# A change to a kernel

A Trainium2 kernel in raw Bass. Each change is traced through the code before it is run; then its result is given, and at the end why.

## The inputs

From the reference program:

~~~python
D_MODEL = 1024
BATCH = 1
SEQ = 512
DEPTH = 1
MLA_HEADS = 8
MLA_NOPE = 64
MLA_ROPE = 32
MLA_V = 64
MLA_Q_LORA = 512
MLA_KV_LORA = 256
DIL_HEADS = 8
DIL_HEAD_DIM = 64
DIL_PATTERNS = ((128, 1), (512, 4), (2048, 16))
DIL_WIDTH = DIL_HEADS * DIL_HEAD_DIM
MIX_WIDTH = MLA_HEADS * MLA_V + DIL_WIDTH
IN_COLS = MLA_Q_LORA + MLA_KV_LORA + MLA_ROPE + 3 * DIL_WIDTH
SPLITS = (MLA_Q_LORA,
          MLA_Q_LORA + MLA_KV_LORA,
          MLA_Q_LORA + MLA_KV_LORA + MLA_ROPE,
          MLA_Q_LORA + MLA_KV_LORA + MLA_ROPE + DIL_WIDTH,
          MLA_Q_LORA + MLA_KV_LORA + MLA_ROPE + 2 * DIL_WIDTH)
D_FF = 2816
CONV_WIDTH = 3
ROPE_THETA = 10000.0
EPS = 1e-6
Q_BLOCK = 128
NEG_INF = -1e30
DEPTH_2 = 2
MIX_WIDTH_2 = D_MODEL
DA_WIDTH = MIX_WIDTH_2 // 2
SC_WIDTH = MIX_WIDTH_2 // 4
LRU_WIDTH = MIX_WIDTH_2 - DA_WIDTH - SC_WIDTH
DA_HEAD_DIM = 64
DA_HEADS = DA_WIDTH // (2 * DA_HEAD_DIM)
NUM_BUCKETS = 32
MAX_DISTANCE = 128
SUBLN_EPS = 1e-5
SC_KERNEL = 3
def setup_inputs(seed=0):
    out = dict(first_inputs(seed))
    for name, value in second_inputs(seed + 1).items():
        if name != "x":
            out[name + "_2"] = value
    return out
def setup_inputs(seed=0):
    import zlib
    import numpy as np
    out = dict(_drawn_inputs(seed))
    spreads = {}
    factors = {'g_mix_norm': 5.883,
     'g_q_lat': 8.0,
     'g_kv_lat': 3.434,
     'g_mla_q_nope': 8.0,
     'g_mla_q_pe': 8.0,
     'g_mla_k_nope': 8.0,
     'g_mla_k_pe': 8.0,
     'g_dil_q': 8.0,
     'g_dil_k': 8.0,
     'b_conv': 4.054,
     'ffn1_norm_2': 4.244,
     'lam_k1_2': 5.199,
     'lam_k2_2': 8.0,
     'subln_gain_2': 20.081,
     'lru_conv_b_2': 113.392,
     'lru_ba_2': 200.0,
     'lru_bx_2': 200.0,
     'ffn2_norm_2': 6.284,
     'final_norm_2': 20.871,
     'lru_wa_2': 28.008,
     'lru_lambda_2': 25.312,
     'lru_conv_w_2': 8.0,
     'lru_wx_2': 8.0}
    for name, (base, spread) in spreads.items():
        noise = np.random.default_rng([zlib.crc32(name.encode()), seed]).standard_normal(out[name].shape)
        drawn = base * np.exp(spread * noise) if base else spread * noise
        out[name] = __import__('jax').numpy.asarray(drawn.astype(out[name].dtype))
    for name, factor in factors.items():
        out[name] = (out[name] * factor).astype(out[name].dtype)
    return out
~~~

## The kernel

This version passes the check below. Parts that the changes do not touch are left out, as marked.

~~~python
from contextlib import ExitStack
import math
import numpy as np
import concourse.bass as bass
from concourse import mybir
from concourse.alu_op_type import AluOpType as ALU
ACT = mybir.ActivationFunctionType
F32 = mybir.dt.float32
F32R = mybir.dt.float32r
I32 = mybir.dt.int32
P = 128
S = 512
# ... lines 13 to 68 left out
    at, n = {}, 0
# ... lines 70 to 72 left out
        at[name] = n
        n += w
    return at, n
def layer_plan():
    at, n = {}, 0
    for name, w in (("ffn1", 8), ("mix", 8), ("ffn2", 8), ("next", 8), ("subln", 1), ("sc_w", 6), ("lru_w", 8),
                    ("lru_b", 2), ("lambda", 2), ("ba", 2), ("bx", 2), ("lam", 4), ("lam_init", 1),
                    ("sub_scale", 1)):
        at[name] = n
# ... lines 82 to 95 left out
LOG_EXP = "natural_log_exp_and_others"
# ... lines 97 to 113 left out
    def at(self, *step):
        if not self.built:
            return None, 0
        kind, v = self.value[step]
        return self.sems[kind], v
# ... lines 119 to 123 left out
def build(nc, wstream, ada_in, x_in, pos_in, cols_in, layer_in, const_in, strip_in, bucket_in, rel_in, lru_in, y_out):
    scratch = nc.dram_tensor("bias_by_distance", (8, 640), F32, kind="Internal").ap()
    strips_dram = nc.dram_tensor("bias_strips", (8, P, S), F32, kind="Internal").ap()
    with ExitStack() as ctx:
        sig = Signals(nc, ctx)
        inc, land, at = sig.inc, sig.land, sig.at
        top = [-(-nc.sbuf_base // 64) * 64]
        def place(name, shape, dt=F32, where=None):
            if where is None:
                where = top[0]
                top[0] += -(-int(np.prod(shape[1:])) * 4 // 32) * 32
                assert top[0] <= nc.sbuf_usable_end, name
# ... lines 136 to 142 left out
        big = top[0]
# ... lines 144 to 192 left out
        vtok2 = region("vtok2", 34.5, [P, 4, P])
# ... lines 194 to 209 left out
        def ffn_gain(f, j):
            if f == "c":
                return col("ffn1_0", j)
            return lcol(int(f[1]), "mix" if f[0] == "1" else "next", j)
# ... lines 214 to 243 left out
        def pe_program(pe):
# ... lines 245 to 249 left out
            def unit(u, banks, inputs, parts, order=range(DT), width=P):
                pe.wait_ge(*at("lo", u))
                for kt in order:
                    if inputs:
                        pe.wait_ge(*at(*inputs(kt)))
                    for m in range(2):
                        hi, lo = parts(kt)
                        ins = mm3(bank(banks[m]), u % 2, kt * 2 + m, P, hi, lo, kt == order[0], kt == order[-1])
# ... lines 258 to 366 left out
            def turn(t):
                tile, rows, by, _, _ = source(t)
                n = TURNED.index(t)
                pe.wait_ge(*at("tile", t))
                if t == "pe":
                    pe.wait_ge(*at("turn_by"))
                    pe.wait_ge(*at("lat_lo", "q", 2))
                elif t[0] == "q":
                    pe.wait_ge(*(at("sin", before(TURNED, t, 2)) if n >= 2 else at("lat_lo", "q", 3)))
                b = 6 if t[0] == "z" else 6 + n % 2
                pe.matmul(bank(b, rows), turn_by[by][0:rows, 0:rows], tile, start=True, stop=True).then_inc(*inc("turned_t", "turned_t", t))
            def scale(t, b, *free):
                for step in free:
# ... lines 380 to 399 left out
            for n, t in enumerate(PROJECTED):
                if n + 1 < len(PROJECTED):
                    product(PROJECTED[n + 1])
                if t in TURNED:
                    turn(t)
# ... lines 405 to 417 left out
            def head_scores(h, *free):
                for step in free:
# ... lines 420 to 429 left out
                if h > 0:
                    pe.wait_ge(*at("top", h - 1))
# ... lines 432 to 435 left out
                ins.then_inc(*inc("scores", "scores", h))
            def head_values(h):
                pe.wait_ge(*(at("values_ok", h // 2) if h < 8 else at("tile", ("z", 8 + (h - 8) // 2))))
                pe.wait_ge(*(at("turned", h - 1, 1) if h else at("tile", ("v", 3))))
# ... lines 440 to 442 left out
                ins.then_inc(*inc("values", "values", h))
            def head_turn(h):
                pe.wait_ge(*at("prob", h))
                for b in range(3):
                    if b == 2:
                        pe.wait_ge(*at("turned", h, 0))
                    elif b == 1 and h % 2 == 0:
                        pe.wait_ge(*at("vtok", h))
                    else:
                        pe.wait_ge(*(at("turned", h - 1, 2 - b) if h else at("head", ("k", 6))))
# ... lines 453 to 457 left out
                    ins.then_inc(*inc("turn", "turn", h, b))
            def head_mix(h, *free):
                lo = 64 * (h % 2)
                for step in free:
# ... lines 462 to 464 left out
                for j in (0, 1, 3, 2):
                    pe.wait_ge(*at("turned", h, KAT[j][0]))
                    ins = pe.matmul(ps[lo:lo + 64, 5, P * j:S], vtok[:, j, lo:lo + 64], PT[:, KAT[j][2]:KAT[j][2] + S - P * j],
                                    start=(j == 0), stop=(j == 2))
                ins.then_inc(*inc("mix", "mix", h))
            def z_half(j, half, b, *free):
# ... lines 471 to 473 left out
                for step in free:
# ... lines 475 to 484 left out
            for h in range(8):
                z_half(h, 0, 6, ("sin", ("z", h - 1) if h else ("q", 7)))
                pe.wait_ge(*at("top", h))
# ... lines 488 to 493 left out
                turn(("z", h))
# ... lines 495 to 521 left out
            def wo_rest(c, kts, *free):
                u = N_WO + 2 + c // 4
                pe.wait_ge(*at("lo", u))
                for step in free:
# ... lines 526 to 530 left out
            for h in range(8, HEADS):
                wo_part(h - 8)
                if h < 10:
                    pe.wait_ge(*at("top", h))
# ... lines 535 to 541 left out
                if h == HEADS - 1:
                    pe.wait_ge(*at("out_lo", 13))
                    for c in range(4):
                        wo_rest(c, (0, 1, 2), ("x_part", 7) if c == 3 else ("top", h))
# ... lines 546 to 551 left out
            for c in range(4, 8):
                wo_rest(c, range(4), {4: ("turned", HEADS - 1, 2), 5: ("turned", HEADS - 1, 1), 6: ("out_lo", HEADS - 1), 7: ("head", ("z", 7))}[c])
            pe.wait_ge(*at("added", "wo", DT - 1))
            total(6, "wo")
            def feed_forward(f, a_key, before, root):
# ... lines 557 to 567 left out
                for c in range(4):
                    banks = (2 * (c % 2), 2 * (c % 2) + 1)
# ... lines 570 to 574 left out
                    for part in range(3):
# ... lines 576 to 578 left out
                        for kt in range(n):
# ... lines 580 to 582 left out
                            for m in range(2):
                                ins = mm3(bank(banks[m]), u % 2, kt * 2 + m, P, hhi[:, t, :], hlo[:, t, :], t == 0, t == FT - 1)
                        ins.then_inc(*inc("unit", "unit", u))
            feed_forward("c", "conv", [("x_wo", 0), ("x_wo", 1), ("x_wo", 2), ("x_wo", 4)], False)
            def layer(l):
# ... lines 588 to 597 left out
                def quarter(n):
                    c, m, half = 2 + n // 4, n // 2 % 2, n % 2
                    u = in2[c]
                    if n % 4 == 0:
                        pe.wait_ge(*at("lo", u))
                    if n == 0:
                        pe.wait_ge(*at("total_read", f"in2{l}"))
                    if n % 2 == 0 and n >= 4:
                        pe.wait_ge(*at("z2", l, 2 * IN2_ORDER[c - 1] + m))
                    for kt in range(4 * half, 4 * half + 4):
                        ins = mm3(bank(6 + m), u % 2, kt * 2 + m, P, ahi[:, kt, :], alo[:, kt, :], kt == 0, kt == DT - 1)
                    if n % 4 == 3:
                        ins.then_inc(*inc("unit", "unit", u))
                    elif half:
                        ins.then_inc(*inc("tile_mm", "z2_mm", l, 2 * IN2_ORDER[c] + m))
                def scores(h, m):
                    lo = 64 * m
                    if m == 0:
                        pe.wait_ge(*at("z2", l, h))
                        pe.wait_ge(*at("z2", l, 4 + h))
                    if h == 0 and m == 0:
                        pe.wait_ge(*at("z2", l, 5))
                    else:
                        pe.wait_ge(*at("top2", l, *((h, 0) if m else (h - 1, 1))))
                    for i in Q_ORDER:
                        b, off, _ = QAT[i]
                        ins = pe.matmul(ps[:, b, off:off + P * (i + 1)], z2[lo:lo + 64, h, P * i:P * (i + 1)],
                                        z2[lo:lo + 64, 4 + h, 0:P * (i + 1)], start=True, stop=True)
                    ins.then_inc(*inc("scores", "scores2", l, h, m))
                def values(h, *free):
                    pe.wait_ge(*at("z2", l, 8 + h))
                    for step in free:
                        pe.wait_ge(*at(*step))
# ... lines 631 to 643 stand in the diff
                                    src, to = QAT[i][2] + P * j, KAT[j][1] + P * (i - j)
                                    ins = pe.transpose(ps[:, (3, 4, 3)[b], to:to + P], EE[h % 2][0][:, src:src + P], C("ident"))
                        ins.then_inc(*inc("turn", "turn2", l, h, b))
                def mix(h):
                    pe.wait_ge(*at("vtok2", l, h))
                    if h > 0:
                        pe.wait_ge(*at("mixed_lo", l, h - 1))
                    for i in range(4):
                        if i < 3:
                            pe.wait_ge(*at("turned2", l, h, i))
                        for j in range(i + 1):
                            src = KAT[j][2] + P * (i - j)
                            ins = pe.matmul(ps[:, 5, P * i:P * (i + 1)], PT2[:, src:src + P], vtok2[:, j, :], start=(j == 0), stop=(j == i))
                    ins.then_inc(*inc("mix", "mix2", l, h))
                def features(h):
                    pe.wait_ge(*at("otok", l, h))
                    for i in range(4):
                        ins = pe.transpose(ps[:, 5, P * i:P * (i + 1)], otok[:, P * i:P * (i + 1)], C("ident"))
                    ins.then_inc(*inc("features", "features", l, h))
                def lru_gates(f, *free):
                    pe.wait_ge(*at("lru_x", l, f))
                    pe.wait_ge(*at("bd", LAYERS - 1))
                    for step in free:
                        pe.wait_ge(*at(*step))
                    pe.matmul(bank(3), bd[l][:, f, :], W[0][:], start=True, stop=True).then_inc(*inc("gate_mm", "gate_mm", l, f, 0))
                    pe.matmul(bank(4), bd[l][:, 2 + f, :], W[0][:], start=True, stop=True).then_inc(*inc("gate_mm", "gate_mm", l, f, 1))
                def out_part(c):
                    u = UNIT[f"wout{l}", c // 4]
                    pe.wait_ge(*at("lo", u))
                    pe.wait_ge(*(at("x_part2", l, c - 2) if c >= 2 else at("z2", l, 20 + c)))
                    for kt in range(4):
                        if c == 0:
                            pe.wait_ge(*at("mixed_lo", l, 4 + kt))
                        ins = mm3(bank(6 + c % 2), u % 2, wo_block(c, kt), P, *mixed_parts(4 + kt), kt == 0, kt == 3)
                    ins.then_inc(*(inc("unit", "unit", u) if c % 4 == 3 else inc("tile_mm", "out_part", l, c)))
                def out_rest(c):
                    u = UNIT[f"wout{l}", 2 + c // 4]
                    pe.wait_ge(*at("lo", u))
                    if c >= 4:
                        pe.wait_ge(*at(f"x_wout{l}", c - 4))
                    for kt in range(4):
                        if c == 0:
                            pe.wait_ge(*at("mixed_lo", l, kt))
                        ins = mm3(bank(c % 4), u % 2, wo_block(c, kt), P, *mixed_parts(kt), kt == 0, kt == 3)
                    if c % 2:
                        ins.then_inc(*(inc("unit", "unit", u) if c % 4 == 3 else inc("tile_mm", "out_rest", l, c)))
                quarter(0)
                scores(0, 0)
                quarter(1)
                quarter(2)
                scores(0, 1)
                quarter(3)
# ... lines 696 to 737 stand in the diff
                lru_gates(1, ("vtok2", l, 2))
                quarter(28)
# ... lines 740 to 756 stand in the diff
                    out_rest(c)
                feed_forward(f"2{l}", f"2{l}", [(f"x_wout{l}", 4 + n) for n in range(4)], True)
            for l in range(LAYERS):
                layer(l)
            pe.wait_ge(*at("added", "end", DT - 1))
            total(6, "end")
        def act_program(act):
            def split(u):
                act.wait_ge(*at("raw", AT[UNITS[u]]))
                if u >= 2:
                    act.wait_ge(*at("unit", u - 2))
                act.activation(whi[u % 2][:], raw[AT[UNITS[u]] % 2][:], ACT.Copy).then_inc(*inc("hi", "hi", u))
            def root(b, key):
                act.wait_ge(*at("total", key))
                act.activation(rstd[:], bank(b), ACT.Sqrt, bias=EPS, scale=1.0 / D).then_inc(*inc("total_read", "total_read", key))
            def residual(name, gain, sum_key, banks_done, j0=0):
                for m in range(2):
                    j = j0 + m
                    act.wait_ge(*at(name, j))
                    if gain:
                        if j == 0 and banks_done:
                            act.wait_ge(*at(*banks_done))
                        act.activation(ahi[:, j, :], x[:, j, :], ACT.Copy, scale=gain(j)).then_inc(*inc("a_hi", "a_hi", sum_key, j))
                for m in range(2):
                    j = j0 + m
                    act.wait_ge(*(at("added", sum_key, j - 2) if j >= 2 else at("clear", sum_key)))
                    act.activation(sq[m][:], x[:, j, :], ACT.Square).then_inc(*inc("x_sq", "x_sq", sum_key, j))
            def modulated(key, g, sh):
                for j in range(DT):
                    act.wait_ge(*at("scaled", key, j))
# ... lines 787 to 806 left out
            for l in range(LAYERS):
                act.dma_start(bd[l][:], lru_in[l]).then_inc(*land("d_bd", "bd", l))
# ... lines 809 to 868 left out
            def z_out(j, b):
                u = UNIT["z", 6 + j - j % 2]
                act.wait_ge(*(at("unit", u) if j % 2 else at("z_mm", j)))
                if j < 8:
                    act.activation((zq if j < 4 else zk)[:, j % 4, :], bank(b), ACT.Copy)
                    squares(("z", j), P, b)
                else:
                    act.activation(zv[:, j - 8, :], bank(b), ACT.Copy).then_inc(*inc("tile", "tile", ("z", j)))
# ... lines 877 to 896 left out
            def head_exp(h):
                act.wait_ge(*at("top", h))
# ... lines 899 to 902 left out
                ins.then_inc(*inc("exp", "exp", h))
            def head_values(h):
                act.wait_ge(*at("values", h))
                if h:
                    act.wait_ge(*at("mix", h - 1))
                act.activation(vtok[:], ps[:, 4, :].rearrange("p (j d) -> p j d", j=4), ACT.Copy).then_inc(*inc("vtok", "vtok", h))
            def head_turned(h):
                if h >= 1:
                    act.wait_ge(*at("mix", h - 1))
                for b, w, to in ((0, 512, 0), (1, 512, 512), (2, 256, 1024)):
                    act.wait_ge(*at("turn", h, b))
                    act.activation(PT[:, to:to + w], ps[:, (3, 4, 3)[b], 0:w], ACT.Copy).then_inc(*inc("turned", "turned", h, b))
            def head_out(h):
                lo = 64 * (h % 2)
                act.wait_ge(*at("mix", h))
                out = mla_out[h // 2][0][lo:lo + 64, :] if h < 8 else ahi[lo:lo + 64, h // 2, :]
                act.activation(out, ps[lo:lo + 64, 5, :], ACT.Copy).then_inc(*inc("out_hi", "out_hi", h))
            head_values(0)
            head_exp(0)
            for h in range(8):
                if h % 2 == 0:
                    split(8 + h // 2)
                z_out(h, 6)
# ... lines 926 to 928 left out
                head_out(h)
# ... lines 930 to 933 left out
            z_out(8, 6)
            z_out(9, 0)
            split(13)
            head_values(8)
            z_out(10, 6)
            head_exp(8)
            z_out(11, 6)
            split(14)
            for h in range(8, HEADS):
# ... lines 943 to 949 left out
                head_out(h)
# ... lines 951 to 997 left out
            def layer(l):
# ... lines 999 to 1002 left out
                act.preload_act_table_set(LOG_EXP)
                split(k + 3)
                def exp(h, m):
                    act.wait_ge(*at("top2", l, h, m))
                    st, e = stat[2 * (h % 2) + m], EE[h % 2][m]
                    for i in Q_ORDER:
                        w = slice(QAT[i][2], QAT[i][2] + P * (i + 1))
                        ins = act.activation(e[:, w], e[:, w], ACT.Exp, bias=st[:, 4 + i:5 + i], accum_out=st[:, 8 + i:9 + i])
                    ins.then_inc(*inc("exp", "exp2", l, h, m))
                def values(h):
                    act.wait_ge(*at("values2", l, h))
                    if h > 0:
                        act.wait_ge(*at("mix2", l, h - 1))
                    act.activation(vtok2[:], ps[:, 4, :].rearrange("p (j d) -> p j d", j=4), ACT.Copy).then_inc(*inc("vtok", "vtok2", l, h))
                def turned(h):
                    if h > 0:
                        act.wait_ge(*at("mix2", l, h - 1))
                    for b, w, to in ((0, 512, 0), (1, 512, 512), (2, 256, 1024)):
                        act.wait_ge(*at("turn2", l, h, b))
                        act.activation(PT2[:, to:to + w], ps[:, (3, 4, 3)[b], 0:w], ACT.Copy).then_inc(*inc("turned", "turned2", l, h, b))
                def sub_square(h):
                    act.wait_ge(*at("mix2", l, h))
                    if h > 0:
                        act.wait_ge(*at("sub_sq", l, h - 1))
                    for i in range(4):
                        ins = act.activation(sq[0][:, P * i:P * (i + 1)], ps[:, 5, P * i:P * (i + 1)], ACT.Square, accum_out=tiny(h, SUM)[:, i:i + 1])
                    ins.then_inc(*inc("sub_sq", "sub_sq", l, h))
                def sub_seed(h):
                    act.wait_ge(*at("sub_mean", l, h))
                    act.activation(tiny(h, LOG), tiny(h, MEAN), ACT.Ln, scale=1.0 / P).then_inc(*inc("sub_seed", "sub_log", l, h))
                    act.wait_ge(*at("sub_log", l, h))
                    act.activation(tiny(h, SEED), tiny(h, LOG), ACT.Exp, scale=-0.5).then_inc(*inc("sub_seed", "sub_seed", l, h))
                def head_out(h):
                    act.wait_ge(*at("features", l, h))
                    act.activation(mixed_parts(h)[0], bank(5), ACT.Copy, scale=lsmall[l][:, 6:7]).then_inc(*inc("mixed_hi", "mixed_hi", l, h))
# ... lines 1038 to 1040 left out
                def lru_in(f):
                    act.wait_ge(*at("z2", l, 12 + f))
                    if f > 0:
                        act.wait_ge(*at("scan", l, f - 1))
                    act.activation(W[0][:], z2[:, 12 + f, :], ACT.Identity, bias=lcol(l, "lru_b", f), scale=lcol(l, "lru_w", 6 + f))\
                        .then_inc(*inc("lru_1", "lru_1", l, f))
                def lru_gates(f):
                    nsp = lsmall[l][:, 22 + f:23 + f]
                    act.preload_act_table(ACT.Sigmoid)
                    act.wait_ge(*at("gate_mm", l, f, 0))
                    act.activation(W[1][:], bank(3), ACT.Sigmoid, bias=lcol(l, "ba", f))
                    act.wait_ge(*at("gate_mm", l, f, 1))
                    act.activation(W[2][:], bank(4), ACT.Sigmoid, bias=lcol(l, "bx", f)).then_inc(*inc("gate_x", "gate_x", l, f))
                    act.wait_ge(*at("gate_x", l, f))
                    act.activation(W[4][:], W[1][:], ACT.Tanh, scale=nsp)
                    act.preload_act_table_set(LOG_EXP)
                    act.activation(W[3][:], W[1][:], ACT.Exp, scale=nsp).then_inc(*inc("tanh", "tanh", l, f))
                def lru_sqrt(f):
                    act.preload_act_table(ACT.Sqrt)
                    act.wait_ge(*at("mult", l, f))
                    act.activation(W[4][:], W[4][:], ACT.Sqrt).then_inc(*inc("lru_sqrt", "lru_sqrt", l, f))
                    act.preload_act_table_set(LOG_EXP)
                def conv_in(f):
                    act.wait_ge(*at("conv_p", l, f))
                    if f > 0:
                        act.wait_ge(*at("mixed", l, 4))
                    act.activation(tmp[1][:], z2[:, 18 + f, :], ACT.Copy, scale=lcol(l, "sc_w", 4 + f)).then_inc(*inc("sc_1", "sc_1", l, f))
                def gelu(f):
                    act.wait_ge(*at("z2", l, 20 + f))
                    if f > 0:
                        act.wait_ge(*at("mixed", l, 6))
                    act.activation(tmp[2][:], z2[:, 20 + f, :], ACT.Gelu_apprx_tanh).then_inc(*inc("gelu", "gelu", l, f))
                exp(0, 0)
# ... lines 1074 to 1128 stand in the diff
                    residual(f"x_wout{l}", lambda j: lcol(l, "ffn2", j), f"2{l}", None, 2 * c)
                    if c in (1, 3):
                        split(k + 15 + c // 2)
                if l + 1 < LAYERS:
                    feed_forward(f"2{l}", f"1{l + 1}", lambda j: ffn_gain(f"2{l}", j), f"2{l}")
                else:
                    feed_forward(f"2{l}", "end", None, f"2{l}")
            for l in range(LAYERS):
                layer(l)
            root(6, "end")
        def dve_program(dve):
            def split(u):
                dve.wait_ge(*at("hi", u))
                s, r = u % 2, AT[UNITS[u]] % 2
                dve.tensor_tensor(wlo[s][:], raw[r][:], whi[s][:].bitcast(F32), ALU.subtract).then_inc(*inc("lo_dve", "lo", u))
            def root(key):
                dve.wait_ge(*at("total_read", key))
                dve.reciprocal(rstd[:], rstd[:]).then_inc(*inc("rstd", "rstd", key))
            def clear(key):
                dve.memset(rstd[:], 0.0).then_inc(*inc("clear", "clear", key))
            def add_square(key, j):
                dve.wait_ge(*at("x_sq", key, j))
                dve.wait_ge(*(at("added", key, j - 1) if j else at("clear", key)))
                dve.tensor_tensor(rstd[:], rstd[:], sq[j % 2][:], ALU.add).then_inc(*inc("added", "added", key, j))
            def residual(step, name, scale, gain, sum_key, j0):
                dve.wait_ge(*at(*step))
                for m in range(2):
                    dve.scalar_tensor_tensor(x[:, j0 + m, :], bank(2 * (j0 // 2 % 2) + m), scale(j0 + m), x[:, j0 + m, :], ALU.mult, ALU.add)\
                        .then_inc(*inc("x", name, j0 + m))
                if gain:
                    for m in range(2):
# ... lines 1160 to 1211 left out
            for l in range(LAYERS):
# ... lines 1213 to 1216 left out
                dve.tensor_tensor(lsmall[l][:, 6:7], lcol(l, "subln"), lcol(l, "sub_scale"), ALU.mult)
# ... lines 1218 to 1354 left out
            def head_top(h):
                dve.wait_ge(*at("scores", h))
                if h in (0, 8):
                    dve.wait_ge(*at("strip", h // 8))
                if h >= 2:
                    dve.wait_ge(*at("turn", h - 2, 2))
# ... lines 1361 to 1368 left out
                dve.tensor_scalar(st[:, 4:8], st[:, 0:4], -1.0, None, ALU.mult).then_inc(*inc("top", "top", h))
            def head_prob(h):
                st = stat[h % 2]
                dve.wait_ge(*at("exp", h))
# ... lines 1373 to 1377 left out
                ins.then_inc(*inc("prob", "prob", h))
            def head_out(h):
                lo = 64 * (h % 2)
                hi = mla_out[h // 2][0][lo:lo + 64, :] if h < 8 else ahi[lo:lo + 64, h // 2, :]
                small_part = mla_out[h // 2][1][lo:lo + 64, :] if h < 8 else alo[lo:lo + 64, h // 2, :]
                dve.wait_ge(*at("out_hi", h))
                dve.tensor_tensor(small_part, ps[lo:lo + 64, 5, :], hi.bitcast(F32), ALU.subtract).then_inc(*inc("out_lo", "out_lo", h))
# ... lines 1385 to 1387 left out
            for h in range(8):
# ... lines 1389 to 1396 left out
                head_out(h)
# ... lines 1398 to 1417 left out
            for h in range(8, HEADS):
# ... lines 1419 to 1430 left out
                head_out(h)
# ... lines 1432 to 1498 left out
            def layer(l):
                feed_forward(f"1{l}", f"in2{l}", f"1{l}")
                k = UNIT[f"in2{l}", IN2_ORDER[0]]
                def z_out(t):
                    n, m = IN2_ORDER.index(t // 2), t % 2
                    if n < 2:
                        dve.wait_ge(*at("unit", k + n))
                    else:
                        dve.wait_ge(*(at("unit", k + n) if m else at("z2_mm", l, t)))
                    dve.tensor_tensor(z2[:, t, :], bank(2 * n + m if n < 2 else 6 + m), rstd[:], ALU.mult).then_inc(*inc("z2", "z2", l, t))
                def top(h, m):
# ... lines 1510 to 1522 left out
                    dve.tensor_scalar(st[:, 4:8], st[:, 0:4], -1.0, None, ALU.mult).then_inc(*inc("top", "top2", l, h, m))
                def prob(h):
# ... lines 1525 to 1538 left out
                    ins.then_inc(*inc("prob", "prob2", l, h))
                def sub_mean(h):
                    dve.wait_ge(*at("sub_sq", l, h))
                    dve.wait_ge(*at("floor", l, h))
                    dve.tensor_tensor(tiny(h, MEAN), tiny(h, SUM), tiny(h, FLOOR), ALU.add).then_inc(*inc("sub_mean", "sub_mean", l, h))
                def sub_scale(h):
                    y = tiny(h, SEED)
                    dve.wait_ge(*at("sub_seed", l, h))
                    dve.tensor_tensor(tiny(h, SQUARE), y, y, ALU.mult).then_inc(*inc("sub_mean", "sub_y2", l, h))
                    dve.wait_ge(*at("sub_y2", l, h))
                    dve.scalar_tensor_tensor(tiny(h, SQUARE), tiny(h, MEAN), -0.5 / P, tiny(h, SQUARE), ALU.mult, ALU.mult)\
                        .then_inc(*inc("sub_mean", "sub_my2", l, h))
                    dve.wait_ge(*at("sub_my2", l, h))
                    dve.scalar_tensor_tensor(tiny(h, SCALE), tiny(h, SQUARE), 1.5, y, ALU.add, ALU.mult).then_inc(*inc("sub_mean", "sub_scale", l, h))
                    dve.wait_ge(*at("sub_scale", l, h))
                    if h > 0:
                        dve.wait_ge(*at("features", l, h - 1))
                    dve.tensor_tensor(otok[:].rearrange("p (i d) -> p i d", i=4), ps[:, 5, :].rearrange("p (i d) -> p i d", i=4),
                                      tiny(h, SCALE).unsqueeze(2).broadcast_to([P, 4, P]), ALU.mult).then_inc(*inc("otok", "otok", l, h))
                def head_out(h):
                    hi, lo = mixed_parts(h)
                    dve.wait_ge(*at("mixed_hi", l, h))
                    dve.scalar_tensor_tensor(lo, bank(5), lsmall[l][:, 6:7], hi.bitcast(F32), ALU.mult, ALU.subtract)\
                        .then_inc(*inc("mixed_lo", "mixed_lo", l, h))
# ... lines 1563 to 1566 left out
                def lru_in(f):
                    dve.wait_ge(*at("lru_1", l, f))
                    for d in range(1, 4):
                        if d > 1:
                            dve.wait_ge(*at("lru_tap", l, f, d - 1))
                        dve.scalar_tensor_tensor(W[0][:, d:], z2[:, 12 + f, 0:S - d], lcol(l, "lru_w", 2 * (3 - d) + f), W[0][:, d:],
                                                 ALU.mult, ALU.add)\
                            .then_inc(*(inc("lru_x", "lru_tap", l, f, d) if d < 3 else inc("lru_x", "lru_x", l, f)))
                def lru_mult(f):
                    r, th = W[1][:], W[4][:]
                    dve.wait_ge(*at("tanh", l, f))
                    dve.tensor_scalar(r, th, -1.0, None, ALU.add).then_inc(*inc("gate_dve", "tanh_1", l, f))
                    dve.wait_ge(*at("tanh_1", l, f))
                    dve.reciprocal(r, r).then_inc(*inc("gate_dve", "tanh_r", l, f))
                    dve.wait_ge(*at("tanh_r", l, f))
                    dve.scalar_tensor_tensor(th, th, 2.0, r, ALU.mult, ALU.mult).then_inc(*inc("gate_dve", "mult_0", l, f))
                    dve.wait_ge(*at("mult_0", l, f))
                    dve.tensor_scalar(th, th, 2.0 ** -116, None, ALU.max).then_inc(*inc("gate_dve", "mult", l, f))
                def lru_scan(f):
                    dve.wait_ge(*at("lru_sqrt", l, f))
                    dve.wait_ge(*at("lru_gx", l, f))
                    dve.tensor_tensor(W[2][:], W[2][:], W[4][:], ALU.mult).then_inc(*inc("scan", "lru_bx", l, f))
                    dve.wait_ge(*at("lru_bx", l, f))
                    dve.tensor_tensor_scan(z2[:, 12 + f, :], W[3][:], W[2][:], 0.0, ALU.mult, ALU.add).then_inc(*inc("scan", "scan", l, f))
                def conv_out(f):
                    dve.wait_ge(*at("sc_1", l, f))
                    for d in range(1, 3):
                        if d > 1:
                            dve.wait_ge(*at("sc_tap", l, f, d - 1))
                        dve.scalar_tensor_tensor(tmp[1][:, d:], z2[:, 18 + f, 0:S - d], lcol(l, "sc_w", 2 * (2 - d) + f), tmp[1][:, d:], ALU.mult, ALU.add)\
                            .then_inc(*inc("sc_tap", "sc_tap", l, f, d))
                    dve.wait_ge(*at("sc_tap", l, f, 2))
                    dve.tensor_tensor(z2[:, 14 + f, :], tmp[1][:], z2[:, 14 + f, :], ALU.mult).then_inc(*inc("mixed", "mixed", l, 4 + f))
                def gated(f):
                    dve.wait_ge(*at("gelu", l, f))
                    dve.wait_ge(*at("scan", l, f))
                    dve.tensor_tensor(z2[:, 12 + f, :], tmp[2][:], z2[:, 12 + f, :], ALU.mult).then_inc(*inc("mixed", "mixed", l, 6 + f))
                def x_part(c):
                    u = UNIT[f"wout{l}", c // 4]
                    dve.wait_ge(*(at("unit", u) if c % 4 == 3 else at("out_part", l, c)))
                    dve.tensor_tensor(x[:, c, :], bank(6 + c % 2), x[:, c, :], ALU.add).then_inc(*inc("x_part", "x_part2", l, c))
                split(k + 2)
                root(f"in2{l}")
                dve.wait_ge(*at("rstd", f"in2{l}"))
                z_out(0)
                z_out(1)
                z_out(4)
                z_out(5)
                split(k + 3)
                top(0, 0)
                z_out(8)
# ... lines 1618 to 1684 stand in the diff
                    x_part(c)
                    if c == 3:
                        split(k + 13)
                split(k + 14)
                for c in range(4):
                    residual(("unit", k + 13 + c // 2) if c % 2 else ("out_rest", l, 2 * c + 1), f"x_wout{l}", lambda j: 1.0,
                             lambda j: lcol(l, "ffn2", j), f"2{l}", 2 * c)
                    if c in (1, 3):
                        split(k + 15 + c // 2)
                feed_forward(f"2{l}", f"1{l + 1}" if l + 1 < LAYERS else "end", f"2{l}")
            for l in range(LAYERS):
                layer(l)
            root("end")
            dve.wait_ge(*at("rstd", "end"))
            for j in range(DT):
                dve.wait_ge(*at("x_sq", "end", j))
                dve.scalar_tensor_tensor(x[:, j, :], x[:, j, :], col("final", j), rstd[:], ALU.mult, ALU.mult).then_inc(*inc("y", "y", j))
        def pool_program(pool):
            pool.memset(small[:, 0:1], 1e-6)
            pool.memset(small[:, 2:3], math.pi / 2)
            pool.memset(small[:, 3:4], 1.0).then_inc(*inc("constants", "smalls"))
            pool.memset(sel[:], 0.0).then_inc(*inc("constants", "sel_clear"))
            pool.memset(own[:], 1.0).then_inc(*inc("constants", "own_clear"))
            pool.wait_ge(*at("own_clear"))
            pool.memset(sel[:, SEL_LQ:SEL_LQ + 16], 1e-6 / 512)
            pool.memset(sel[:, SEL_LKV:SEL_LKV + 8], 1e-6 / 256)
            pool.memset(sel[:, SEL_LKV + 8:SEL_LKV + 10], 1.0 / 256)
            pool.memset(sel[0:64, SEL_Q + 16:SEL_Q + 17], 1.0 / 64)
            pool.memset(sel[0:64, SEL_Z + 16:SEL_Z + 17], 1.0 / 64)
            pool.memset(sel[0:64, SEL_K + 10:SEL_K + 11], 1.0 / 64).then_inc(*inc("constants", "sel_low"))
            pool.wait_ge(*at("sel_low"))
# ... lines 1716 to 1751 left out
            pool.wait_ge(*at("top", 7))
# ... lines 1753 to 1763 left out
            def layer(l):
# ... lines 1765 to 1769 left out
                def lru_gx(f):
                    pool.wait_ge(*at("gate_x", l, f))
# ... lines 1772 to 1915 left out
def kernel(**inputs):
# ... lines 1917 to 1932 left out
    for l in range(LAYERS):
# ... lines 1934 to 1936 left out
        lam_init = 0.8 - 0.6 * math.exp(-0.3 * l)
        layers.append(columns_of(LCOL, NLCOL, {
            "ffn1": v["ffn1_norm_2"][l], "mix": v["mix_norm_2"][l], "ffn2": v["ffn2_norm_2"][l],
# ... lines 1940 to 1942 left out
            "bx": v["lru_bx_2"][l], "lam": lam, "lam_init": np.full(P, lam_init), "sub_scale": np.full(P, 1.0 - lam_init)}))
# ... lines 1944 to 1947 left out
    arrays = {
# ... lines 1949 to 1958 left out
        "lru_in": lru,
# ... lines 1960 to 1969 left out
~~~

## The check

Each version is built for the chip and then run in the instruction-level simulator with its race detector on. The run must end, and the outputs must be finite and agree with the reference within bounds. A version can fail by a data race, a semaphore race, a deadlock, NaN or inf, wrong values, a read of memory that it has not written, or a refusal by the build. The simulator fills memory that was never written with NaN and refuses most reads of bytes that still belong to an earlier tile.

## Change 1, to the kernel above

~~~diff
--- before.py
+++ after.py
@@ -631,13 +631,11 @@
                     for j in range(4):
                         ins = pe.transpose(ps[:, 4, P * j:P * (j + 1)], z2[:, 8 + h, P * j:P * (j + 1)], C("ident"))
                     ins.then_inc(*inc("values", "values2", l, h))
-                def turn(h, *free):
-                    pe.wait_ge(*at("prob2", l, h))
+                def turn(h, banks, *free):
                     for step in free:
                         pe.wait_ge(*at(*step))
-                    for b in range(3):
-                        if b == 2:
-                            pe.wait_ge(*at("turned2", l, h, 0))
+                    for b in banks:
+                        pe.wait_ge(*(at("turned2", l, h, 0) if b == 2 else at("prob2", l, h)))
                         for j in range(4):
                             if KAT[j][0] == b:
                                 for i in range(j, 4):
@@ -696,42 +694,45 @@
                 quarter(4)
                 values(0)
                 quarter(5)
+                quarter(6)
+                turn(0, (0, 1), ("vtok2", l, 0))
                 scores(1, 0)
-                quarter(6)
-                turn(0, ("vtok2", l, 0))
+                turn(0, (2,))
                 quarter(7)
                 quarter(8)
-                scores(1, 1)
                 mix(0)
                 quarter(9)
+                scores(1, 1)
                 quarter(10)
                 quarter(11)
                 features(0)
                 quarter(12)
+                values(1, ("turned2", l, 0, 1))
                 quarter(13)
-                values(1, ("turned2", l, 0, 1))
                 quarter(14)
+                turn(1, (0, 1), ("vtok2", l, 1))
                 scores(2, 0)
+                turn(1, (2,))
                 quarter(15)
-                turn(1, ("vtok2", l, 1))
                 quarter(16)
+                mix(1)
                 quarter(17)
                 scores(2, 1)
-                mix(1)
                 lru_gates(0, ("turned2", l, 1, 2))
                 quarter(18)
                 quarter(19)
+                features(1)
                 quarter(20)
-                features(1)
                 quarter(21)
                 quarter(22)
+                turn(2, (0, 1), ("gate_x", l, 0))
+                scores(3, 0)
+                turn(2, (2,))
                 quarter(23)
-                scores(3, 0)
                 quarter(24)
-                turn(2, ("gate_x", l, 0))
                 quarter(25)
+                scores(3, 1)
                 quarter(26)
-                scores(3, 1)
                 values(2, ("turned2", l, 2, 1))
                 quarter(27)
                 mix(2)
@@ -740,17 +741,18 @@
                 quarter(29)
                 features(2)
                 quarter(30)
+                values(3, ("gate_x", l, 1))
                 quarter(31)
-                values(3, ("gate_x", l, 1))
+                turn(3, (0, 1), ("vtok2", l, 3))
                 quarter(32)
-                turn(3, ("vtok2", l, 3))
+                turn(3, (2,))
                 quarter(33)
+                mix(3)
                 quarter(34)
-                mix(3)
                 quarter(35)
+                features(3)
                 out_part(0)
                 out_part(1)
-                features(3)
                 for c in range(2, DT):
                     out_part(c)
                 for c in range(DT):
@@ -1074,55 +1076,54 @@
                 exp(0, 1)
                 split(k + 4)
                 values(0)
+                turned(0)
                 exp(1, 0)
-                turned(0)
                 split(k + 5)
-                exp(1, 1)
                 sub_square(0)
                 sub_seed(0)
+                exp(1, 1)
                 split(k + 6)
                 head_out(0)
                 values(1)
                 lru_in(0)
+                turned(1)
                 exp(2, 0)
-                turned(1)
                 split(k + 7)
-                exp(2, 1)
                 sub_square(1)
                 sub_seed(1)
+                exp(2, 1)
                 lru_gates(0)
                 split(k + 8)
                 lru_sqrt(0)
                 head_out(1)
+                turned(2)
                 lru_in(1)
                 exp(3, 0)
                 split(k + 9)
-                turned(2)
                 exp(3, 1)
                 values(2)
                 sub_square(2)
-                split(k + 10)
                 sub_seed(2)
                 lru_gates(1)
+                split(k + 10)
+                lru_sqrt(1)
                 head_out(2)
-                lru_sqrt(1)
                 values(3)
+                turned(3)
+                split(k + 11)
                 conv_in(0)
-                split(k + 11)
-                turned(3)
                 conv_in(1)
+                sub_square(3)
+                sub_seed(3)
                 split_mixed(4)
                 split_mixed(5)
                 act.preload_act_table(ACT.Gelu_apprx_tanh)
                 gelu(0)
+                head_out(3)
                 gelu(1)
-                act.preload_act_table_set(LOG_EXP)
                 split_mixed(6)
-                sub_square(3)
                 split_mixed(7)
-                sub_seed(3)
                 split(k + 12)
-                head_out(3)
                 split(k + 13)
                 split(k + 14)
                 for c in range(4):
@@ -1618,67 +1619,67 @@
                 top(0, 1)
                 z_out(9)
                 split(k + 4)
+                z_out(2)
                 prob(0)
-                z_out(2)
                 top(1, 0)
                 z_out(3)
                 split(k + 5)
-                top(1, 1)
                 z_out(6)
                 sub_mean(0)
                 sub_scale(0)
+                top(1, 1)
                 z_out(7)
                 split(k + 6)
                 head_out(0)
+                z_out(12)
                 prob(1)
-                z_out(12)
+                lru_in(0)
                 top(2, 0)
-                lru_in(0)
                 z_out(13)
                 split(k + 7)
                 z_out(14)
-                top(2, 1)
                 sub_mean(1)
                 sub_scale(1)
+                top(2, 1)
+                lru_mult(0)
                 z_out(15)
-                lru_mult(0)
                 split(k + 8)
                 head_out(1)
-                prob(2)
                 lru_scan(0)
                 z_out(16)
+                prob(2)
                 lru_in(1)
+                z_out(17)
                 top(3, 0)
-                z_out(17)
                 split(k + 9)
                 z_out(10)
                 top(3, 1)
                 z_out(11)
+                split(k + 10)
                 sub_mean(2)
-                split(k + 10)
                 sub_scale(2)
+                lru_mult(1)
+                z_out(18)
+                head_out(2)
                 prob(3)
-                head_out(2)
-                z_out(18)
-                lru_mult(1)
+                lru_scan(1)
                 z_out(19)
-                lru_scan(1)
                 split(k + 11)
                 conv_out(0)
+                conv_out(1)
                 z_out(20)
-                conv_out(1)
+                sub_mean(3)
+                sub_scale(3)
                 split_mixed(4)
                 split_mixed(5)
                 gated(0)
                 z_out(21)
-                sub_mean(3)
+                head_out(3)
                 gated(1)
                 split_mixed(6)
-                sub_scale(3)
                 split_mixed(7)
                 clear(f"2{l}")
                 split(k + 12)
-                head_out(3)
                 x_part(0)
                 x_part(1)
                 for c in range(2, DT):
~~~

### Trace

1. The diff, in order.
- PE `turn(h, banks, *free)`: the bank list becomes an argument. The `prob2` wait moves inside the loop for b = 0 and 1, and b = 2 waits `turned2(h,0)`. It touches PSUM banks 3, 4, 3 and EE.
- PE schedule of `layer`: each of turns 0 to 3 is split into (0, 1) and (2,). Scores, values, mix and features move among the quarters, touching banks 3, 4, 5, 6, 7 and the score banks.
- ACT schedule: `turned`, `exp`, `sub_square`, `sub_seed(3)`, `lru_sqrt(1)`, `split(k+10)`, `split(k+11)` and `head_out(3)` move. One `preload_act_table_set(LOG_EXP)` after the gelus goes.
- DVE schedule: `prob`, `top`, `z_out`, `lru_*`, `split(k+10)`, `sub_mean(3)`, `sub_scale(3)` and `head_out(3)` move.

2. Order of the weight units. The DVE `z_out` calls run 0,1,4,5,8,9,2,3,6,7,12,13,14,15,16,17,10,11,18,19,20,21, so `IN2_ORDER` is 0,2,4,1,3,6,7,8,5,9,10. With `c = 2 + n // 4`, quarters 4c-8 to 4c-5 use unit k+c. Even quarters from 4 wait for z2 of tiles 8,9,2,3,6,7,12,13,14,15,16,17,10,11,18,19.

3. Does the split turn protect its banks? For h = 0, b = 0 and 1 wait `prob2(0)`, after `vtok2(0)` has freed bank 4. For b = 2, `turned2(0,0)` says that ACT has read bank 3. For h = 1, `mix(0)` earlier on PE waited for `turned2(0, 0..2)`, so bank 3 is free, and `vtok2(1)` frees bank 4. For h = 2, `gate_x(0)` comes from the second sigmoid, which reads bank 4, after the one that reads bank 3. The split leaves no gap here.

4. Head 0, can it run? PE: quarter 4, values 0, quarters 5 and 6, turn 0 (0,1), scores(1,0), turn 0 (2), quarter 7. DVE has `z_out(2)` before `prob(0)`, and `z_out(2)` needs quarter 5, which precedes the turn. ACT reaches `turned(0)` after `values(0)`, and `split(k+4)` needs only unit k+2 (quarter 3). scores(1,0) needs `top2(0,1)`, already past on DVE. `exp(1,0)` follows `turned(0)`, which needs turn (2), and that needs `turned2(0,0)`, the first copy of the same call. It advances.

5. Head 0 to head 1. Quarter 8 needs lo(k+4) and z2(2). mix(0), quarter 9, scores(1,1), quarters 10 and 11, then features(0). ACT `split(k+5)` needs quarter 7, then `sub_square(0)` needs mix 0. DVE `split(k+5)`, `z_out(6)` (quarter 9), `sub_mean(0)`, `sub_scale(0)`, `top(1,1)`. ACT `sub_seed(0)` waits for `sub_mean(0)`, and DVE before it waits for hi(k+5), which ACT issued before `sub_square(0)`, and for quarter 9 in `z_out(6)`. This ordering of split against seed is what makes the head advance.

6. Head 1. PE: quarters 12 to 14, turn 1 (0,1), scores(2,0), turn 1 (2), quarter 15, quarter 16, mix 1, quarter 17, scores(2,1), gates 0. DVE `z_out(12)` needs quarter 13. ACT `lru_in(0)` comes before `turned(1)`, so DVE `lru_in(0)` is fed before `top(2,0)`. ACT `split(k+7)` needs quarter 15 and stands before `sub_square(1)`. DVE `split(k+7)` stands before `sub_mean(1)`, matching ACT's order. Clear.

7. Head 2, first half. ACT `lru_in(1)` now stands after `turned(2)`, while DVE `lru_in(1)` stands before `top(3,0)`. Does turn 2 need `top(3,0)`? Turn 2 needs `prob2(2)`, before `lru_in(1)` on DVE, and scores(3,0) between its parts needs `top2(2,1)`, earlier. So `turned(2)` ends and `lru_1(1)` follows. DVE `lru_scan(0)` now precedes `prob(2)` and needs the Pool's `lru_gx(0)`. The wait shown there is `gate_x(0)`; the Pool's order of calls is left out, so nothing is claimed on it.

8. Head 2, second half. The new ACT list reads: `exp(3, 0)`, `split(k + 9)`, `exp(3, 1)`, `values(2)`, `sub_square(2)`, `sub_seed(2)`, `lru_gates(1)`, `split(k + 10)`, `lru_sqrt(1)`, `head_out(2)`. The new DVE list reads: `top(3, 1)`, `z_out(11)`, `split(k + 10)`, `sub_mean(2)`, `sub_scale(2)`, `lru_mult(1)`.
Does the pair of split and seed still match? DVE `split(k+10)` begins with `dve.wait_ge(*at("hi", u))`. The increment `inc("hi", "hi", u)` is on ACT's `split(u)`, and for k+10 that call now follows `sub_seed(2)`.
ACT `sub_seed(2)` begins with `act.wait_ge(*at("sub_mean", l, h))`. That step is incremented by DVE `sub_mean(2)`, which now follows DVE `split(k+10)`.
So ACT waits for DVE's `sub_mean(2)`, DVE waits for ACT's hi(k+10), and each producer lies behind the other's wait in program order. The Trainium skill's PSUM page says that ScalarE and VectorE queues are strict FIFO, so neither can step past its wait.

9. Can another increment open either wait? The `hi` semaphore is incremented by ACT splits only, in unit order, and the k+10 one is blocked; k+11 is later still. The `sub_mean` semaphore takes `sub_mean`, `sub_y2`, `sub_my2` and `sub_scale`, all from DVE. The last of them before the block are those of head 1, at lower counts. Nothing opens it.

10. Was it so before? The old ACT had `sub_square(2)`, `split(k + 10)`, `sub_seed(2)`, and the old DVE had `sub_mean(2)`, `split(k + 10)`, `sub_scale(2)`. DVE's mean needed only the square, then ACT's split gave hi, so there was no cycle. Both moves of the change together close it.

11. Are both points reached? PE supplies quarters 25 and 27 for `z_out(10)` and `z_out(11)`, values 2 after z2(10), and mix 2 with `mixed_lo(1)` already given. `sub_square(2)` then completes. Layer 0 therefore arrives at the cycle. PE later stops in features(2), which waits for `otok(2)`.

12. The rest, briefly. `turn(3, ...)` uses `vtok2(3)` and sits behind mix 2's waits on `turned2(2, ...)`. `head_out(3)` now falls between the gelus, with out_part(0) behind features(3); DVE `z_out(21)` needs unit k+10, quarter 35, which precedes features(3). The dropped table preload bears on cost or table choice only. None of this is reached.

13. Weighing: the turn split, bank reuse and earlier heads hold on the printed lines. The cycle between `sub_seed(2)` on ACT and `split(k+10)` on DVE is certain on every schedule, in the first layer. The forecast is a deadlock.

Verdict before the run: it deadlocks (chance of passing: 2 in 100).

### Result

The version deadlocked.

~~~text
DeadlockException: Deadlock detected!
simulate(): machine quiescent with 47 timeline(s) still parked — deadlock:
  core 0 I-17359: parked on SemWait { wait: SyncWait { sync_type: semaphore, id: 124, ant_name: Some("s_hi"), wait_mode: sem_ge_imm, wait_value: Some(99), wait_reg: None }, receive_overhead_ns: 7 }
  core 0 I-18943: parked on SemWait { wait: SyncWait { sync_type: semaphore, id: 143, ant_name: Some("s_gate_x"), wait_mode: sem_ge_imm, wait_value: Some(2), wait_reg: None }, receive_overhead_ns: 35 }
  core 0 I-1901: parked on SemWait { wait: SyncWait { sync_type: semaphore, id: 200, ant_name: Some("s_sub_mean"), wait_mode: sem_ge_imm, wait_value: Some(9), wait_reg: None }, receive_overhead_ns: 8 }
[cut]
~~~

## Trying a fix

Step 8 found it. `s_sub_mean` at 9 is four counts each for heads 0 and 1 plus `sub_mean(2)`; `s_hi` at 99 is likely DVE's `split(k + 10)`. `s_gate_x` at 2 is downstream. DVE's split must follow `sub_scale(2)`, keeping ACT's new order.

~~~diff
--- before.py
+++ after.py
@@ -1656,7 +1656,7 @@
                 top(3, 1)
                 z_out(11)
-                split(k + 10)
                 sub_mean(2)
                 sub_scale(2)
+                split(k + 10)
                 lru_mult(1)
                 z_out(18)
~~~

`sub_mean(2)` now waits only for the square and the floor, so ACT passes `sub_seed(2)` and reaches its `split(k + 10)` through `lru_gates(1)`, which needs only `lru_x(1)` from DVE. PE needs lo(k+10) first at quarter 32, after features(2). The new risk is the unreached tail: head 3 between the gelus and the dropped table preload. On the printed lines that tail advances; Pool's order is left out. A pass is likely. Chance of passing: 88 in 100.

The patched version passed the check.

The patched version passed, so the cycle is gone, and the later order of layer 0 and the second layer completes in the simulator; it was not run on a chip. The patch cures the fault. It gives up the one place where the change put DVE's `split(k + 10)` ahead of `sub_mean(2)`, and keeps ACT's new order. The try says that DVE's split must follow `sub_scale(2)`, which is too strict: following `sub_mean(2)`, as in the old order, is enough, since ACT reaches its own `split(k + 10)` through `sub_seed(2)` and `lru_gates(1)`, which need nothing from `sub_scale(2)`. Moving ACT's `split(k + 10)` before `sub_seed(2)` would also break the cycle. No run tested either order.

## Why change 1 failed

The rule is that two in-order engines must not each wait for an increment queued behind the other's wait. It comes from the code's waits and from the Trainium skill's page on PSUM, by which ScalarE and VectorE queues are strict FIFO. Before the change, ACT's split stood ahead of `sub_seed(2)` and DVE's mean ahead of its split. A chip would hang too (not run).

The trace in hindsight. The forecast of a deadlock was right. Step 8 decided it by setting both new lists side by side, and steps 9 to 11 closed the ways out: no other increment, no such cycle before, and the point is reached. Step 7 left Pool's order of calls open because its lines are left out; the patched version keeps the same `lru_scan(0)` placement and passes, which settles that doubt. The trace named no second fault, and the patched version's run showed none.

To carry over. When a schedule change moves calls on two in-order engines, compare the two new lists together: if each engine waits for an increment that stands behind the other's wait, and no other increment can open either wait, the two block each other.
